# A change to a kernel

A Trainium2 kernel in raw Bass. Each change is traced through the code before it is run; then its result is given, and at the end why.

## The inputs

From the reference program:

~~~python
D_MODEL = 1024
BATCH = 1
SEQ = 256
DEPTH = 2
DEC_BATCH = 8
DEC_SEQ = 4
PAST_LEN = 2048
PAGE_SIZE = 128
D_A = D_MODEL // 2
D_B = D_MODEL // 2
CONV_A_WIDTH = 31
CONV_B_WIDTH = 3
POOL_WINDOWS = (2, 4, 8, 16)
N_POOL_GROUPS = len(POOL_WINDOWS)
POOL_GROUP = D_MODEL // N_POOL_GROUPS
POOL_HIST = max(POOL_WINDOWS) - 1
D_FF = 256 * ((8 * D_MODEL // 3 + 255) // 256)
N_EVEN = (DEPTH + 1) // 2
N_ODD = DEPTH // 2
EPS = 1e-6
kernel_name = "hybrid_conv_pool_macaron_decode_step"
_drawn_inputs = setup_inputs
def setup_inputs(seed: int = 0) -> dict:
    key = jax.random.key(seed)
    ks = jax.random.split(key, 24)
    f32 = jnp.float32
    nrm = lambda k, shape, s: jax.random.normal(k, shape, f32) * s
    return {
        "x_prompt": nrm(ks[0], (BATCH, SEQ, D_MODEL), 1.0),
        "x_sample": nrm(ks[1], (DEC_BATCH, DEC_SEQ, D_MODEL), 1.0),
        "state_conv_a": nrm(ks[2], (N_EVEN, DEC_BATCH, CONV_A_WIDTH - 1, D_A), 0.5),
        "state_conv_b": nrm(ks[3], (N_EVEN, DEC_BATCH, CONV_B_WIDTH - 1, D_B), 0.5),
        "state_pool": nrm(ks[4], (N_ODD, DEC_BATCH, POOL_HIST, D_MODEL), 1.0),
        "norm_g": 1.0 + nrm(ks[5], (DEPTH, 3, D_MODEL), 0.02),
        "ffn_w_in": nrm(ks[6], (DEPTH, 2, D_MODEL, 2 * D_FF), D_MODEL ** -0.5),
        "ffn_w_out": nrm(ks[7], (DEPTH, 2, D_FF, D_MODEL), D_FF ** -0.5),
        "mix_w_in": nrm(ks[8], (N_EVEN, D_MODEL, 2 * D_A + 3 * D_B), D_MODEL ** -0.5),
        "conv_a_w": nrm(ks[9], (N_EVEN, CONV_A_WIDTH, D_A), CONV_A_WIDTH ** -0.5),
        "conv_a_b": nrm(ks[10], (N_EVEN, D_A), 0.02),
        "ln_a_g": 1.0 + nrm(ks[11], (N_EVEN, D_A), 0.02),
        "ln_a_b": nrm(ks[12], (N_EVEN, D_A), 0.02),
        "conv_b_w": nrm(ks[13], (N_EVEN, CONV_B_WIDTH, D_B), CONV_B_WIDTH ** -0.5),
        "mix_w_out": nrm(ks[14], (N_EVEN, D_A + D_B, D_MODEL), (D_A + D_B) ** -0.5),
        "pool_w": nrm(ks[15], (N_ODD, N_POOL_GROUPS, POOL_GROUP, POOL_GROUP), POOL_GROUP ** -0.5),
        "pool_b": nrm(ks[16], (N_ODD, D_MODEL), 0.02),
        "pool_scale": 0.5 + nrm(ks[17], (N_ODD, D_MODEL), 0.05),
        "final_norm_g": 1.0 + nrm(ks[18], (D_MODEL,), 0.02),
    }
def setup_inputs(seed=0):
    import zlib
    import numpy as np
    out = dict(_drawn_inputs(seed))
    spreads = {}
    factors = {'conv_a_b': 3.808, 'ln_a_g': 6.301, 'ln_a_b': 8.0, 'pool_b': 7.922, 'final_norm_g': 2.905}
    for name, (base, spread) in spreads.items():
        noise = np.random.default_rng([zlib.crc32(name.encode()), seed]).standard_normal(out[name].shape)
        drawn = base * np.exp(spread * noise) if base else spread * noise
        out[name] = __import__('jax').numpy.asarray(drawn.astype(out[name].dtype))
    for name, factor in factors.items():
        out[name] = (out[name] * factor).astype(out[name].dtype)
    return out
~~~

## The kernel

This version passes the check below. Parts that the changes do not touch are left out, as marked.

~~~python
from contextlib import ExitStack
import concourse.bass as bass
from concourse import mybir
F32 = mybir.dt.float32
F32R = mybir.dt.float32r
ALU = mybir.AluOpType
ACT = mybir.ActivationFunctionType
P = 128
PROMPT, SEQS, STEP = 256, 8, 4
T = PROMPT + SEQS * STEP
D = 1024
KD = D // P
DFF = 2816
KF = DFF // P
DA = 512
KA = DA // P
TAPS_A, TAPS_B = 31, 3
HA, HB, HC = TAPS_A - 1, TAPS_B - 1, 15
WINDOWS = (2, 4, 8, 16)
EPS = 1e-6
RING, SLOT = 4, 2048
UNITS = KF // 2
IN_CHUNKS = 2 * UNITS
QUARTERS = 4
Q_SPLIT = ((0, 6), (6, 12), (12, 18), (18, 22))
OUT_CHUNKS = QUARTERS * len(Q_SPLIT)
FFN_CHUNKS = IN_CHUNKS + OUT_CHUNKS
A_UNITS = 10
A_CHUNKS = A_UNITS + 4
FFN_BASE = (0, FFN_CHUNKS + A_CHUNKS, 2 * FFN_CHUNKS + A_CHUNKS, 3 * FFN_CHUNKS + A_CHUNKS + 1)
A_BASE = FFN_CHUNKS
C_BASE = 3 * FFN_CHUNKS + A_CHUNKS
CHUNKS = C_BASE + 1 + FFN_CHUNKS
SPLIT_NORMS = (0, 1, 2, 3, 4, 5)
DIRECT_NORMS = (0, 1, 2, 3, 4, 5)
FFN_NORM = (0, 2, 3, 5)
NEXT_NORM = (1, 3, 4, 6)
FIRST_IN = 3 * (((0, 0), (1, 0), (0, 1), (1, 1)),) + (((0, 0), (0, 1), (1, 0), (1, 1)),)
SUM_STEPS = KD - 1
R_BANK = 2
A_OUT_BANK = (3, 0, 1, 2, 4, 5, 6, 7)
C_BANK = (0, 1, 2, 3, 5, 6, 7, 4)
PC_G, PC_WA, PC_BA, PC_LG, PC_LB, PC_WB, PC_PB, PC_PS = 0, 56, 180, 184, 188, 192, 204, 212
PARAMS = 220
def sum_bank(n):
    return 3 if n > 0 else 5
def stat_bank(n):
    return 4 if n != 5 else 7
def out_bank(m):
    return 4 + m % 4
def build(nc, a):
    ctx = ExitStack()
    with ctx:
        def sb(name, shape, dt=F32):
            return ctx.enter_context(nc.sbuf_tensor(name, shape, dt))
        def sem(name):
            return ctx.enter_context(nc.semaphore(name))
        w_raw = sb("w_raw", [P, RING, SLOT])
        w_hi = sb("w_hi", [P, RING, SLOT], F32R)
        w_lo = sb("w_lo", [P, RING, SLOT], F32R)
        x = sb("x", [P, KD, T])
        x_hi = sb("x_hi", [P, KD, T], F32R)
        x_lo = sb("x_lo", [P, KD, T], F32R)
        h_hi = sb("h_hi", [P, KF, T], F32R)
        h_lo = sb("h_lo", [P, KF, T], F32R)
        gate_buf = sb("gate_buf", [P, 4, T])
        scaled, acted = gate_buf[:, 0:2, :], gate_buf[:, 2:4, :]
        norm_buf = sb("norm_buf", [P, 4, T])
        squares, rms, square_sum = norm_buf[:, 0:2, :], norm_buf[:, 2, :], norm_buf[:, 3, :]
        r = sb("r", [P, T])
        ones = sb("ones", [P, P])
        ident = sb("ident", [P, P])
        taps_hi = sb("taps_hi", [P, TAPS_A], F32R)
        taps_lo = sb("taps_lo", [P, TAPS_A])
        eps = sb("eps", [P, 1])
        primed = sb("primed", [P, 1])
        par = sb("par_sb", [P, PARAMS])
        bias_scaled = sb("bias_scaled", [P, KD])
        count_i = sb("count_i", [P, HC], mybir.dt.int32)
        inv_count = sb("inv_count", [P, len(WINDOWS), HC])
        head = sb("head", [P, 2, HC])
        mix = sb("mix", [P, 5760])
        psum = ctx.enter_context(nc.psum_tensor("psum", [P, 8, 512], F32))
        ea_w, eb_w = HA + PROMPT + SEQS * (HA + STEP), HB + PROMPT + SEQS * (HB + STEP)
        ext_a = mix[:, 0:KA * ea_w].rearrange("p (i n) -> p i n", i=KA)
        eb0 = KA * ea_w
        ext_b = mix[:, eb0:eb0 + KA * eb_w].rearrange("p (i n) -> p i n", i=KA)
        y0 = eb0 + KA * eb_w
        y_a = mix[:, y0:y0 + KA * T].rearrange("p (i n) -> p i n", i=KA)
        y_b = mix[:, y0 + KA * T:y0 + 2 * KA * T].rearrange("p (i n) -> p i n", i=KA)
        ln_sq = y_b
        inverse_std = square_sum
        row_hi, row_lo = (h[:, 0:2, :].rearrange("p a b -> p (a b)")[:, 0:HA + PROMPT] for h in (h_hi, h_lo))
        diag_hi, diag_lo = (
            h[:, KD:KF, :].rearrange("p a b -> p (a b)")[:, 0:TAPS_A * P].rearrange("p (k n) -> p k n", k=TAPS_A)
            for h in (h_hi, h_lo))
        n_prod = SEQS * STEP * TAPS_A
        tap_prod = norm_buf[:, :, :].rearrange("p a b -> p (a b)")[:, 0:n_prod].rearrange(
            "p (s t k) -> p s t k", s=SEQS, t=STEP)
        n_hist = SEQS * HC
        n_tail = HC + SEQS * STEP
        ec_w = HC + PROMPT + SEQS * (HC + STEP)
        taken = [0]
        def of_mix(tiles, n):
            taken[0] += tiles * n
            return mix[:, taken[0] - tiles * n:taken[0]].rearrange("p (i n) -> p i n", i=tiles)
        state_c = of_mix(KD, SEQS * (HC + STEP)).rearrange("p i (s n) -> p (i s) n", s=SEQS)
        prompt_tail = of_mix(KD, HC)
        xg_tail = of_mix(KD, n_tail)
        y_out = mix[:, taken[0]:taken[0] + KD * T].rearrange("p (i n) -> p i n", i=KD)
        ext_c = of_mix(KD, ec_w)
        c_squares = of_mix(2, T)
        c_square = [c_squares[:, m % 2, :] for m in range(4)] + [norm_buf[:, m, :] for m in range(4)]
        win = [buf[:, :, :].rearrange("p a b -> p (a b)")[:, 0:2 * ec_w].rearrange("p (i n) -> p i n", i=2)
               for buf in (gate_buf, norm_buf)]
        ext_pair = [ext_c[:, 2 * g:2 * g + 2, :] for g in range(4)]
        win_raw = w_raw[:, C_BASE % RING, 0:2 * ec_w].rearrange("p (i n) -> p i n", i=2)
        pool_win = {1: (win[1], win_raw), 3: (ext_pair[0], ext_pair[1], ext_pair[0], ext_pair[1])}
        def prompt_of(ext, i, hist, at, n=PROMPT):
            return ext[:, i, at:at + n]
        def sample_of(ext, i, hist, at, n=STEP):
            s = ext[:, i, hist + PROMPT:hist + PROMPT + SEQS * (hist + STEP)]
            return s.rearrange("p (s n) -> p s n", s=SEQS)[:, :, at:at + n]
        def bank(b, lo=0, hi=T):
            return psum[:, b, lo:hi]
        def sample_cols(ap):
            return ap.rearrange("p (s n) -> p s n", s=SEQS)
        def pcol(c):
            return par[:, c:c + 1]
        w_landed = [sem(f"w_landed{i}") for i in range(RING)]
        w_high = sem("w_high")
        w_low = sem("w_low")
        w_used = sem("w_used")
        w_first = sem("w_first")
        first_high = sem("first_high")
        first_low = sem("first_low")
        x_landed = [sem(f"x_landed{i}") for i in range(2)]
        par_landed = sem("par_landed")
        hist_ab_landed = sem("hist_ab_landed")
        hist_c_landed = sem("hist_c_landed")
        consts_set = sem("consts_set")
        pads_set = sem("pads_set")
        count_set = sem("count_set")
        x_new = sem("x_new")
        xg_ready = sem("xg_ready")
        x_high = sem("x_high")
        x_low = sem("x_low")
        squared = sem("squared")
        sum_step = sem("sum_step")
        stat_full = sem("stat_full")
        rms_ready = sem("rms_ready")
        r_ready = sem("r_ready")
        pair_full = sem("pair_full")
        gate_scaled = sem("gate_scaled")
        up_scaled = sem("up_scaled")
        gate_acted = sem("gate_acted")
        hid_ready = sem("hid_ready")
        hid_high = sem("hid_high")
        out_full = sem("out_full")
        hid_low = sem("hid_low")
        a_gate_scaled = sem("a_gate_scaled")
        a_gate_acted = sem("a_gate_acted")
        a_evacuated = sem("a_evacuated")
        conv_prompt = sem("conv_prompt")
        tap_products = sem("tap_products")
        taps_high = sem("taps_high")
        taps_low = sem("taps_low")
        diag_ready = sem("diag_ready")
        row_high = sem("row_high")
        row_low = sem("row_low")
        conv_pe_full = sem("conv_pe_full")
        conv_pe_ready = sem("conv_pe_ready")
        ident_zero = sem("ident_zero")
        ident_set = sem("ident_set")
        conv_sample_sum = sem("conv_sample_sum")
        conv_sample = sem("conv_sample")
        prime_done = sem("prime_done")
        y_ready = sem("y_ready")
        y_high = sem("y_high")
        y_low = sem("y_low")
        ln_sum_full = sem("ln_sum_full")
        ln_centred = sem("ln_centred")
        ln_squared = sem("ln_squared")
        ln_var_full = sem("ln_var_full")
        ln_std_ready = sem("ln_std_ready")
        ln_scaled = sem("ln_scaled")
        a_out_full = sem("a_out_full")
        a_state_out = sem("a_state_out")
        c_full = sem("c_full")
        c_hist_ready = sem("c_hist_ready")
        c_evacuated = sem("c_evacuated")
        window_step = sem("window_step")
        square_added = sem("square_added")
        tail_ready = sem("tail_ready")
        state_ready = sem("state_ready")
        c_state_out = sem("c_state_out")
        y_done = sem("y_done")
        out_stored = sem("out_stored")
        own = sem("own")
        block = ctx.enter_context(nc.Block())
        def x_low_count(n, tiles):
            return KD * SPLIT_NORMS.index(n) + tiles
        def x_new_count(n, tiles):
            return KD * (n - 1) + tiles
        def xg_count(n, tiles):
            return KD * (n - 1) + tiles
        @block.sync
        def _(sp):
            def slot_free(c, more=0):
                sp.wait_ge(w_low, c - RING + 1 + more)
                if c == C_BASE + RING:
                    sp.wait_ge(x_new, x_new_count(5, 4))
            def load(c, dst0, src0, dst1, src1):
                sp.dma_start(dst0, src0).then_inc(w_landed[c % RING], 16)
                sp.dma_start(dst1, src1).then_inc(w_landed[c % RING], 16)
            def load_in(f, c, half, unit):
                w = a["ffn_w_in"][f // 2, f % 2].rearrange("(k p) (g n) -> p k g n", p=P, g=2)
                dst = w_raw[:, c % RING, :].rearrange("p (k g n) -> p k g n", k=4, g=2)
                k = slice(4 * half, 4 * half + 4)
                cols = bass.ds(unit * 2 * P, 2 * P)
                load(c, dst[:, :, 0, :], w[:, k, 0, cols], dst[:, :, 1, :], w[:, k, 1, cols])
            def first_loads():
                w = a["ffn_w_in"][0, 0].rearrange("(k p) (g n) -> p k g n", p=P, g=2)
                dst = w_raw[:, 0, :].rearrange("p (k g n) -> p k g n", k=4, g=2)
                for half, landed in ((0, w_first), (1, w_landed[0])):
                    k = slice(2 * half, 2 * half + 2)
                    for g in range(2):
                        sp.dma_start(dst[:, k, g, :], w[:, k, g, 0:2 * P]).then_inc(landed, 16)
                    tiles = slice(4 * half, 4 * half + 4)
                    sp.dma_start(x[:, tiles, :], a["x_t"][:, tiles, :]).then_inc(x_landed[half], 16)
            def load_out(f, c, part, quarter):
                w = a["ffn_w_out"][f // 2, f % 2].rearrange("(k p) n -> p k n", p=P)
                k0, k1 = Q_SPLIT[part]
                km = (k0 + k1) // 2
                dst = w_raw[:, c % RING, 0:(k1 - k0) * 2 * P].rearrange("p (k n) -> p k n", n=2 * P)
                cols = bass.ds(quarter * 2 * P, 2 * P)
                load(c, dst[:, 0:km - k0, :], w[:, k0:km, cols], dst[:, km - k0:k1 - k0, :], w[:, km:k1, cols])
# ... lines 238 to 279 left out
            def mixer_c():
                slot_free(C_BASE)
                w = a["pool_w"][0].rearrange("g (k p) n -> p (g k) n", p=P)
                dst = w_raw[:, C_BASE % RING, :].rearrange("p (k n) -> p k n", k=KD)
                load(C_BASE, dst[:, 0:4, :], w[:, 0:4, :], dst[:, 4:8, :], w[:, 4:8, :])
            def history_ab():
                for i in range(KA):
                    sp.dma_start(sample_of(ext_a, i, HA, 0, HA), a["hist_a"][:, i, :, :]).then_inc(hist_ab_landed, 16)
                    sp.dma_start(sample_of(ext_b, i, HB, 0, HB), a["hist_b"][:, i, :, :]).then_inc(hist_ab_landed, 16)
            def mixer_a_state():
                sp.wait_ge(a_evacuated, 2 * KA)
                sp.wait_ge(hist_ab_landed, 16 * 2 * KA)
                for i in range(KA):
                    sp.dma_start(a["new_a_prompt"][:, i, :], ext_a[:, i, PROMPT:PROMPT + HA]).then_inc(a_state_out, 16)
                    sp.dma_start(a["new_a_sample"][:, i, :, :], sample_of(ext_a, i, HA, STEP, HA)).then_inc(a_state_out, 16)
                    sp.dma_start(a["new_b_prompt"][:, i, :], ext_b[:, i, PROMPT:PROMPT + HB]).then_inc(a_state_out, 16)
                    sp.dma_start(a["new_b_sample"][:, i, :, :], sample_of(ext_b, i, HB, STEP, HB)).then_inc(a_state_out, 16)
            def history_c():
                sp.wait_ge(a_state_out, 16 * 4 * KA)
                sp.wait_ge(y_low, KD)
                sp.dma_start(state_c[:, :, 0:HC], a["hist_c"].rearrange("p i s n -> p (i s) n")).then_inc(hist_c_landed, 16)
            def mixer_c_state():
                sp.wait_ge(state_ready, 2)
                sp.dma_start(a["new_c_prompt"], prompt_tail).then_inc(c_state_out, 16)
                sp.dma_start(a["new_c_sample"].rearrange("p i s n -> p (i s) n"),
                             state_c[:, :, STEP:HC + STEP]).then_inc(c_state_out, 16)
# ... lines 306 to 323 left out
            def low(c, n, more=0):
                pool.wait_ge(w_high, c + 1 + more)
                s = c % RING
                pool.tensor_tensor(w_lo[:, s, 0:n], w_raw[:, s, 0:n], w_hi[:, s, 0:n].bitcast(F32),
                                   ALU.subtract).then_inc(w_low, 1)
# ... lines 329 to 332 left out
            def first(c):
                for k in range(4):
                    if k < 3:
                        pool.wait_ge(first_high, 3 * c + k + 1)
                    else:
                        pool.wait_ge(w_high, c + 1)
                    cols = slice(k * 4 * P, (k + 1) * 4 * P)
                    pool.tensor_tensor(w_lo[:, c, cols], w_raw[:, c, cols], w_hi[:, c, cols].bitcast(F32),
                                       ALU.subtract).then_inc(first_low if k < 3 else w_low, 1)
# ... lines 342 to 377 left out
            def new_state_c():
                pool.wait_ge(tail_ready, KD)
                pool.wait_ge(r_ready, 5)
                pool.wait_ge(hist_c_landed, 16)
                tail_r = r[:, PROMPT - HC:PROMPT].unsqueeze(1).broadcast_to([P, KD, HC])
                pool.tensor_tensor(prompt_tail, xg_tail[:, :, 0:HC], tail_r, ALU.mult).then_inc(state_ready, 1)
                sample_r = sample_cols(r[:, PROMPT:T]).unsqueeze(1).broadcast_to([P, KD, SEQS, STEP])
                pool.tensor_tensor(state_c[:, :, HC:HC + STEP].rearrange("p (i s) n -> p i s n", s=SEQS),
                                   xg_tail[:, :, HC:n_tail].rearrange("p i (s n) -> p i s n", s=SEQS),
                                   sample_r, ALU.mult).then_inc(state_ready, 1)
            def tap_product(i):
                pool.wait_ge(a_evacuated, i + 1)
                if i == 0:
                    pool.wait_ge(par_landed, 16)
                    pool.wait_ge(hist_ab_landed, 16 * 2 * KA)
                else:
                    pool.wait_ge(conv_sample_sum, i)
                row = sample_of(ext_a, i, HA, 0)
                under = bass.AP(row.tensor, row.offset, [[5760, P], [HA + STEP, SEQS], [1, STEP], [1, TAPS_A]])
                taps = par[:, PC_WA + TAPS_A * i:PC_WA + TAPS_A * (i + 1)]
                taps = taps.unsqueeze(1).unsqueeze(1).broadcast_to([P, SEQS, STEP, TAPS_A])
                pool.tensor_tensor(tap_prod, under, taps, ALU.mult).then_inc(tap_products, 1)
# ... lines 400 to 416 left out
        def chunk_cols(c):
            for base in FFN_BASE:
                if base + IN_CHUNKS <= c < base + FFN_CHUNKS:
                    k0, k1 = Q_SPLIT[(c - base - IN_CHUNKS) % 4]
                    return (k1 - k0) * 2 * P
            return SLOT
        @block.scalar
        def _(act):
            def high(c, i=None):
                if c >= CHUNKS:
                    return
                more = 0 if i is None else i
                n = chunk_cols(c)
                act.wait_ge(w_landed[c % RING], 32 * (c // RING + 1) + 32 * more)
                if c >= RING:
                    act.wait_ge(w_used, c - RING + 1 + RING * more)
                act.activation(w_hi[:, c % RING, 0:n], w_raw[:, c % RING, 0:n], ACT.Copy).then_inc(w_high, 1)
            def high_part(n, m):
                if n == 0:
                    act.wait_ge(x_landed[m // 4], 16)
                else:
                    act.wait_ge(x_new, x_new_count(n, m + 1))
                if n in DIRECT_NORMS:
                    act.activation(x_hi[:, m, :], x[:, m, :], ACT.Copy,
                                   scale=pcol(PC_G + KD * n + m)).then_inc(x_high, 1)
                elif n in SPLIT_NORMS:
                    act.wait_ge(xg_ready, xg_count(n, m + 1))
                    b = A_OUT_BANK[m] if n == 2 else out_bank(m)
                    act.activation(x_hi[:, m, :], bank(b), ACT.Copy).then_inc(x_high, 1)
# ... lines 446 to 459 left out
            def norm_tile(n, m):
                high_part(n, m)
                square(n, m)
            def tail(m):
                act.activation(xg_tail[:, m, :], x[:, m, PROMPT - HC:T], ACT.Copy,
                               scale=pcol(PC_G + KD * 4 + m)).then_inc(tail_ready, 1)
            primes = [0]
            def prime(func):
                if primes[0]:
                    act.wait_ge(prime_done, primes[0])
                primes[0] += 1
                act.activation(primed[:, :], eps[:, :], func).then_inc(prime_done, 1)
            def root(n):
                act.wait_ge(stat_full, n + 1)
                act.activation(rms, bank(stat_bank(n)), ACT.Sqrt, bias=eps[:, :],
                               scale=1.0 / D).then_inc(rms_ready, 1)
            def hidden(f, b, z, j, pairs_before):
                act.wait_ge(gate_scaled, pairs_before + 1)
                act.activation(acted[:, z, :], scaled[:, z, :], ACT.Silu).then_inc(gate_acted, 1)
                act.wait_ge(hid_ready, pairs_before + 1)
                act.activation(h_hi[:, j, :], bank(b), ACT.Copy).then_inc(hid_high, 1)
            def hidden_at(f, p, i=None):
                b = 4 * (p // 2 % 2) + 2 * (p % 2)
                if i is None:
                    hidden(f, b, p % 2, p, KF * f + p)
                else:
                    hidden(f, b, p % 2, bass.ds(4 * i + p, 1), 4 * i + (KF * f + p))
# ... lines 487 to 524 left out
            def split_y(k, src):
                act.activation(h_hi[:, k, :], src, ACT.Copy).then_inc(y_high, 1)
# ... lines 527 to 603 left out
            def first(c, k):
                act.wait_ge(w_first if (c, k) in ((0, 0), (0, 1)) else w_landed[c], 32)
                cols = slice(k * 4 * P, (k + 1) * 4 * P)
                act.activation(w_hi[:, c, cols], w_raw[:, c, cols], ACT.Copy).then_inc(first_high if k < 3 else w_high, 1)
# ... lines 608 to 629 left out
            def product(b, s, col, hi, lo, k, first, last):
                w_h, w_l = w_hi[:, s, col:col + P], w_lo[:, s, col:col + P]
                pe.matmul(bank(b), w_h, hi[:, k, :], start=first, stop=False)
                pe.matmul(bank(b), w_h, lo[:, k, :], start=False, stop=False)
                return pe.matmul(bank(b), w_l, hi[:, k, :], start=False, stop=last)
            def add_square(m):
                pe.wait_ge(squared, KD * 5 + m + 1)
                pe.matmul(bank(stat_bank(5)), ones[:, :], c_square[m], start=m == 0,
                          stop=False).then_inc(square_added, 1)
            def stat(n):
                pe.wait_ge(sum_step, SUM_STEPS * (n + 1))
                pe.matmul(bank(stat_bank(n)), ones[:, :], square_sum if n != 5 else c_square[4], start=n != 5, stop=True).then_inc(stat_full, 1)
# ... lines 642 to 745 left out
                def late_part(c):
                    for k in range(KA):
                        pe.wait_ge(y_low, KA + k + 1)
                        for m in range(KA):
                            mm = product(A_OUT_BANK[m], c % RING, k * 512 + m * P, h_hi, h_lo, k, False, k == KA - 1)
                            if k == KA - 1 and m < KA - 1:
                                mm.then_inc(a_out_full, 1)
                    mm.then_inc(w_used, 2)
                def part(c, tiles, k_base, first):
                    for m in tiles:
                        for k in range(KA):
                            mm = product(A_OUT_BANK[m], c % RING, k * 512 + m % 4 * P, h_hi, h_lo, k_base + k,
                                         first and k == 0, not first and k == KA - 1)
                        if not first and m % 4 < 3:
                            mm.then_inc(a_out_full, 1)
                    return mm
                def add_channels(i):
                    if i == PE_TILE:
                        pe.wait_ge(conv_pe_ready, 1)
                    else:
                        pe.wait_ge(conv_prompt, CONV_STEPS * (i + 1))
                    pe.wait_ge(conv_sample, i + 1)
                    return pe.matmul(bank(4), ones[:, :], y_a[:, i, :], start=i == 0, stop=i == KA - 1)
# ... lines 769 to 824 left out
        def _(dve):
            steps = [0]
            def mark(ins):
                steps[0] += 1
                ins.then_inc(own, 1)
            def settle():
                dve.wait_ge(own, steps[0])
            def xg(n, m):
                b = A_OUT_BANK[m] if n == 2 else out_bank(m)
                dve.wait_ge(x_new, x_new_count(n, m + 1))
                dve.tensor_scalar(bank(b), x[:, m, :], pcol(PC_G + KD * n + m), None, ALU.mult).then_inc(xg_ready, 1)
            def close_tile(n, m):
                low_part(n, m)
                add_squares(n, m)
            def low_part(n, m):
                if n in DIRECT_NORMS:
                    dve.wait_ge(x_high, x_low_count(n, m + 1))
                    dve.scalar_tensor_tensor(out=x_lo[:, m, :], in0=x[:, m, :], scalar=pcol(PC_G + KD * n + m),
                                             in1=x_hi[:, m, :].bitcast(F32), op0=ALU.mult,
                                             op1=ALU.subtract).then_inc(x_low, 1)
                elif n in SPLIT_NORMS:
                    b = A_OUT_BANK[m] if n == 2 else out_bank(m)
                    dve.wait_ge(x_high, x_low_count(n, m + 1))
                    dve.tensor_tensor(x_lo[:, m, :], bank(b), x_hi[:, m, :].bitcast(F32), ALU.subtract).then_inc(x_low, 1)
            def add_squares(n, m):
                if m > 0:
                    dve.wait_ge(squared, KD * n + m + 1)
                    if m > 1:
                        dve.wait_ge(sum_step, SUM_STEPS * n + m - 1)
                    dst = square_sum if m == KD - 1 else bank(sum_bank(n))
                    dve.tensor_tensor(dst, bank(sum_bank(n)), squares[:, m % 2, :], ALU.add).then_inc(sum_step, 1)
            def inverse(n, dst):
                dve.wait_ge(rms_ready, n + 1)
                dve.reciprocal(dst, rms).then_inc(r_ready, 1)
                dve.wait_ge(r_ready, n + 1)
# ... lines 860 to 873 left out
            def ffn(f):
# ... lines 875 to 885 left out
                for q in range(QUARTERS):
                    for m in (2 * q, 2 * q + 1):
# ... lines 888 to 891 left out
                        dve.scalar_tensor_tensor(out=x[:, m, :], in0=bank(out_bank(m)), scalar=0.5, in1=x[:, m, :],
                                                 op0=ALU.mult, op1=ALU.add).then_inc(x_new, 1)
                        if n in SPLIT_NORMS and n not in DIRECT_NORMS:
                            xg(n, m)
                    if n == 4:
# ... lines 897 to 904 left out
            def glu(v):
                b = 2 * (v % 2)
                dve.wait_ge(w_used, A_BASE + v + 1)
                dve.tensor_tensor(scaled[:, v % 2, :], bank(b + 1), r[:, :], ALU.mult).then_inc(a_gate_scaled, 1)
                mark(dve.tensor_tensor(bank(b), bank(b), r[:, :], ALU.mult))
                dve.wait_ge(a_gate_acted, v + 1)
                settle()
                mark(dve.tensor_tensor(prompt_of(ext_a, v, HA, HA), bank(b, 0, PROMPT), acted[:, v % 2, 0:PROMPT],
                                       ALU.mult))
                dve.tensor_tensor(sample_of(ext_a, v, HA, HA), sample_cols(bank(b, PROMPT, T)),
                                  sample_cols(acted[:, v % 2, PROMPT:T]), ALU.mult).then_inc(a_evacuated, 1)
# ... lines 916 to 931 left out
            def sum_taps(i):
                dve.wait_ge(tap_products, i + 1)
                res = y_a[:, i, PROMPT:T]
                dve.tensor_reduce(sample_cols(res), tap_prod, mybir.AxisListType.X, ALU.add).then_inc(conv_sample_sum, 1)
                dve.wait_ge(conv_sample_sum, i + 1)
                dve.tensor_scalar(res, res, pcol(PC_BA + i), None, ALU.add).then_inc(conv_sample, 1)
# ... lines 938 to 1010 left out
                def add_out(m):
                    if m % 4 == 3:
                        dve.wait_ge(w_used, A_BASE + A_UNITS + m // 4 * 2 + 2)
                    else:
                        dve.wait_ge(a_out_full, 3 * (m // 4) + m % 4 + 1)
                    dve.tensor_tensor(x[:, m, :], bank(A_OUT_BANK[m]), x[:, m, :], ALU.add).then_inc(x_new, 1)
                    xg(2, m)
# ... lines 1018 to 1022 left out
            def prepare_c():
                dve.wait_ge(a_state_out, 16 * 4 * KA)
                mark(dve.memset(ext_c[:, :, 0:HC], 0.0))
                dve.wait_ge(count_set, 1)
                mark(dve.tensor_copy(inv_count[:, 0, :], count_i[:, :]))
                settle()
                for g in (3, 2, 1, 0):
                    mark(dve.tensor_scalar(inv_count[:, g, :], inv_count[:, 0, :], float(WINDOWS[g]), None, ALU.min))
                settle()
                mark(dve.reciprocal(inv_count[:, :, :], inv_count[:, :, :]))
                mark(dve.tensor_tensor(bias_scaled[:, :], par[:, PC_PB:PC_PB + KD], par[:, PC_PS:PC_PS + KD], ALU.mult))
# ... lines 1034 to 1036 left out
                def scaled_out(m):
                    b, ps = C_BANK[m], pcol(PC_PS + m)
                    dve.wait_ge(c_hist_ready, m + 1)
                    mark(dve.scalar_tensor_tensor(out=prompt_of(ext_c, m, HC, HC), in0=bank(b, 0, PROMPT), scalar=ps,
                                                  in1=r[:, 0:PROMPT], op0=ALU.mult, op1=ALU.mult))
                    dve.scalar_tensor_tensor(out=sample_of(ext_c, m, HC, HC), in0=sample_cols(bank(b, PROMPT, T)),
                                             scalar=ps, in1=sample_cols(r[:, PROMPT:T]), op0=ALU.mult,
                                             op1=ALU.mult).then_inc(c_evacuated, 1)
                def less_own(m):
                    bias = bias_scaled[:, m:m + 1]
                    mark(dve.scalar_tensor_tensor(out=x[:, m, 0:PROMPT], in0=x[:, m, 0:PROMPT], scalar=bias,
                                                  in1=prompt_of(ext_c, m, HC, HC), op0=ALU.add, op1=ALU.subtract))
                    mark(dve.scalar_tensor_tensor(out=sample_cols(x[:, m, PROMPT:T]), in0=sample_cols(x[:, m, PROMPT:T]),
                                                  scalar=bias, in1=sample_of(ext_c, m, HC, HC), op0=ALU.add,
                                                  op1=ALU.subtract))
# ... lines 1052 to 1109 left out
            def final():
                inverse(6, bank(R_BANK))
                for m in range(KD):
                    dve.scalar_tensor_tensor(out=y_out[:, m, :], in0=x[:, m, :], scalar=pcol(PC_G + KD * 6 + m),
                                             in1=bank(R_BANK), op0=ALU.mult, op1=ALU.mult).then_inc(y_done, 1)
# ... lines 1115 to 1124 left out
TAPS_BETWEEN = (10, 6, 8)
PE_TILE = KA - 1
PE_COLS = PC_WA + TAPS_A * PE_TILE
DIAGS_AT_ONCE = 5
CONV_STEPS = TAPS_A + 1
SUM_AT = (4, 6, 8)
ROW_AT = 9
PRODUCTS_AT = (6, 8, 10, 12)
INPUTS = {
# ... lines 1134 to 1137 left out
OUTPUTS = {
# ... lines 1139 to 1142 left out
def kernel(**inputs):
# ... lines 1144 to 1147 left out
    def by_partition(v):
        v = v.reshape(*v.shape[:-1], v.shape[-1] // P, P)
        return np.moveaxis(v, -1, 0)
# ... lines 1151 to 1159 left out
    def history(v):
        return by_partition(v).transpose(0, 3, 1, 2)
# ... lines 1162 to 1170 left out
    aps = {k: nc.dram_tensor(k, s, F32, kind="ExternalInput").ap() for k, s in INPUTS.items()}
    aps |= {k: nc.dram_tensor(k, s, F32, kind="ExternalOutput").ap() for k, s in OUTPUTS.items()}
# ... lines 1173 to 1175 left out
    def prompt_rows(v):
        return np.ascontiguousarray(v.transpose(2, 1, 0).reshape(1, 1, v.shape[2], -1))
    def sample_rows(v):
        return np.ascontiguousarray(v.transpose(2, 3, 1, 0).reshape(1, SEQS, v.shape[3], -1))
# ... lines 1180 to 1184 left out
~~~

## The check

Each version is built for the chip and then run in the instruction-level simulator with its race detector on. The run must end, and the outputs must be finite and agree with the reference within bounds. A version can fail by a data race, a semaphore race, a deadlock, NaN or inf, wrong values, a read of memory that it has not written, or a refusal by the build. The simulator fills memory that was never written with NaN and refuses most reads of bytes that still belong to an earlier tile.

## Change 1, to the kernel above

~~~diff
--- before.py
+++ after.py
@@ -32,7 +32,7 @@
 C_BASE = 3 * FFN_CHUNKS + A_CHUNKS
 CHUNKS = C_BASE + 1 + FFN_CHUNKS
 SPLIT_NORMS = (0, 1, 2, 3, 4, 5)
-DIRECT_NORMS = (0, 1, 2, 3, 4, 5)
+DIRECT_NORMS = (0, 2, 3, 4, 5)
 FFN_NORM = (0, 2, 3, 5)
 NEXT_NORM = (1, 3, 4, 6)
 FIRST_IN = 3 * (((0, 0), (1, 0), (0, 1), (1, 1)),) + (((0, 0), (0, 1), (1, 0), (1, 1)),)
~~~

### Trace

1. The diff has one hunk. `DIRECT_NORMS` loses 1, so each test of norm 1 against it flips. Touched: `high_part(1, m)` on the scalar engine, `low_part(1, m)` on the vector engine, and the `xg(n, m)` call in the vector engine's `ffn(0)`, since `NEXT_NORM[0]` is 1. Banks `out_bank(m)` = 4 + m % 4 and semaphore `xg_ready` are involved. `SPLIT_NORMS` is unchanged.

2. Do the counts on `xg_ready` still meet their waits? In `ffn(0)` the loop runs q = 0..3, m = 2q and 2q+1. After the increment of `x_new`, `xg(1, m)` now runs. It raises `xg_ready` to 1 at m = 0, 5 at m = 4 and 8 at m = 7. The scalar side waits `xg_count(1, m + 1)` = 8*0 + m + 1: 1, 5, 8. Later `xg(2, m)`, called without a condition in `add_out`, takes the count from 9 to 16. Norm 2 stays direct and has no wait on it. Only the vector engine increments it, so the numbers agree.

3. Is there a cycle of waits? `xg(1, m)` waits `x_new_count(1, m + 1)` = m + 1, met by the preceding vector instruction. `high_part(1, m)` waits `x_new`, then `xg_ready`, then raises `x_high`. `low_part(1, m)` waits `x_low_count(1, m + 1)` = 8 + m + 1, because `SPLIT_NORMS.index(1)` is still 1. Each wait points back to an earlier producer. The full placement of `close_tile` is left out, but `xg` sits directly after the update of its tile in the printed loop. No cycle appears.

4. Are data and operands right? `xg` writes x * g in fp32 to `bank(b)`, 288 columns or 1152 bytes, inside a 2 KiB bank. VectorE may write PSUM in a 4-byte dtype, and its only tensor input is SBUF `x`. ScalarE copies the bank to `x_hi` (F32R). `low_part` subtracts `x_hi` with one PSUM input and one SBUF input, so the limit of one PSUM tensor input holds. The split is the same product as before, with the product rounded to fp32 first; any change is at fp32 rounding level. Values stay within reach of the reference.

5. Who orders the bytes of bank 4 at m = 0? The evacuation reads `bank(out_bank(0))`, writes `x` and raises `x_new`. `xg` waits for that value before overwriting the bank, so both the read-after-write on `x` and the overwrite of the bank are closed. ScalarE reads after `xg_ready`; VectorE's second read follows `x_high`. The two readers do not touch the bank together.

6. What of TensorE reusing the bank? Tiles 0 and 4 share bank 4, 1 and 5 bank 5, 2 and 6 bank 6, 3 and 7 bank 7. Quarter 2 therefore writes banks 4 and 5 again, which now hold `xg` data until `low_part(1, 0)` and `low_part(1, 1)` finish. The Trainium skill's PSUM page states that TensorE and another engine on one bank and quadrant at once raise a collision. A release by `x_low` covers the new accesses; a release by `x_new` alone would not. TensorE's output loop is left out, so the point stays open. The printed lines show no release that is too early.

7. Does `stat(1)` collide on bank 4? It waits `sum_step` >= 14. `close_tile` calls `low_part` before `add_squares`, so step 14 follows `low_part(1, 7)`, and through `x_high` all scalar reads. Tile 4's read of bank 4 is earlier in the same strict FIFO queue, and `add_squares(1, 4)` to `(1, 7)` come after it. Partial sums use `sum_bank(1)` = 3, outside banks 4..7. This closes. `square` is partly left out; its increments of `squared` are not named by the diff.

8. Does the next stage disturb live data? `glu` uses banks b = 2 * (v % 2) and b + 1, so 0..3. Of the later uses of 4..7, `add_channels` on bank 4 and `A_OUT_BANK` follow the statistics and the projections that need norm 1. Nothing printed reaches banks 4..7 while norm 1's split is live.

9. Weighing: counts, operands, values and waits close on printed lines. The riskiest new access is the scalar read of `bank(out_bank(m))`, closed against its producer by `act.wait_ge(xg_ready, xg_count(n, m + 1))`. The remaining risk is a data race at quarter 2 of the output loop if the unseen TensorE release counts only `x_new`. No printed line shows that fault, so a pass is forecast with reserve.

Verdict before the run: it passes the check (chance of passing: 64 in 100).

### Result

The version passed the check.

## Why change 1 passed

A near version deadlocked:

~~~text
DeadlockException: Deadlock detected!
simulate(): machine quiescent with 16 timeline(s) still parked — deadlock:
  core 0 I-1560: parked on SemWait { wait: SyncWait { sync_type: semaphore, id: 119, ant_name: Some("xg_ready"), wait_mode: sem_ge_imm, wait_value: Some(9), wait_reg: None }, receive_overhead_ns: 8 }
  core 0 I-4084: parked on SemWait { wait: SyncWait { sync_type: semaphore, id: 121, ant_name: Some("x_low"), wait_mode: sem_ge_imm, wait_value: Some(20), wait_reg: None }, receive_overhead_ns: 12 }
[cut]
~~~

From that version to this one:

~~~diff
--- before.py
+++ after.py
@@ -33,5 +33,5 @@
 CHUNKS = C_BASE + 1 + FFN_CHUNKS
 SPLIT_NORMS = (0, 1, 2, 3, 4, 5)
-DIRECT_NORMS = (0, 1, 4, 5)
+DIRECT_NORMS = (0, 2, 3, 4, 5)
 FFN_NORM = (0, 2, 3, 5)
 NEXT_NORM = (1, 3, 4, 6)
~~~

The place most likely to break is the cumulative count on `xg_ready`. `xg_count(n, tiles)` is `KD * (n - 1) + tiles`, so every earlier norm from 1 on must already have added its 8.

Here norm 1 is not direct, so `if n in SPLIT_NORMS and n not in DIRECT_NORMS: xg(n, m)` runs in `ffn(0)` and adds 8. `high_part(1, m)` waits for 1 to 8. `add_out` then calls `xg(2, m)` without a condition, taking the count to 16. Norms 2 to 5 are direct and wait for nothing on it.

The near version, `(0, 1, 4, 5)`, makes norm 1 direct and norms 2 and 3 not. `xg(1, m)` never runs, and `xg(2, m)` can reach 8 at most, while `high_part(2, 0)` waits for 9. `xg(3, m)` would come only after norm 2. The message shows `xg_ready` parked at 9. The `x_low` wait of 20 = 8 * 2 + 4 is a norm 2 count, likely TensorE's; the message names no engine.

The rule comes from the code; the message confirms it. TensorE's release of banks 4 to 7 is not printed; the race detector was satisfied in this run. A chip run: not run.

The trace in hindsight. Step 2 decided it: 8 increments from `xg(1, m)` against waits of 1 to 8, then 9 to 16 from `xg(2, m)` with no waiter. That is the count the near version broke.

Recounted: bank rows of 288 * 4 = 1152 bytes, quarter 2 on banks 4 and 5, `stat(1)` waiting for 7 * 2 = 14.

Step 6 left one doubt open because TensorE's output loop is left out. The pass shows the detector reported no such race, yet settles nothing about the chip. Step 3 also relied partly on the unseen placement of `close_tile`, and step 7 on queue order; the run ended without deadlock.

To carry over. When a stage is moved between code paths and a semaphore's wait value is computed from the stage number, recount whether every earlier stage still makes its increments, and whether any unconditional increment remains.
